# A change to a kernel

A Trainium2 kernel in raw Bass for eight cores. Each change is traced through the code before it is run; then its result is given, and at the end why.

## The inputs

From the reference program:

~~~python
D_MODEL = 1024
BATCH = 8
SEQ = 8192
DEPTH = 1
DEC_BATCH = 16
DEC_SEQ = 32
PAST_LEN = 1024
CHUNK = 64
EPS = 1e-6
D_INNER = 2 * D_MODEL
M_HEAD_DIM = 64
M_HEADS = D_INNER // M_HEAD_DIM
M_GROUPS = 4
M_HPG = M_HEADS // M_GROUPS
D_STATE = 128
CONV_W = 4
CONV_DIM = D_INNER + 2 * M_GROUPS * D_STATE
A_HEADS = 16
A_KV = 4
A_REP = A_HEADS // A_KV
A_HEAD_DIM = 64
A_WIDTH = A_HEADS * A_HEAD_DIM
WINDOW = 128
BAND = WINDOW // CHUNK
ROT_DIM = A_HEAD_DIM // 4
ROPE_THETA = 500000.0
ATTN_ROWS = min(WINDOW, PAST_LEN)
D_FF = 2816
IN_SIZES = (D_INNER, CONV_DIM, M_HEADS, A_WIDTH, A_KV * A_HEAD_DIM, A_KV * A_HEAD_DIM, D_MODEL, D_MODEL)
D_IN_PROJ = sum(IN_SIZES)
IN_SPLITS = tuple(int(s) for s in np.cumsum(IN_SIZES)[:-1])
def setup_inputs(seed: int = 0) -> dict:
    key = jax.random.key(seed)
    ks = iter(jax.random.split(key, 32))
    f32 = jnp.float32
    def nrm(shape, scale):
        return jax.random.normal(next(ks), shape, f32) * scale
    def gain(shape):
        return 1.0 + nrm(shape, 0.02)
    dt_u = jax.random.uniform(next(ks), (DEPTH, M_HEADS), f32)
    dt0 = jnp.exp(dt_u * (math.log(0.1) - math.log(0.001)) + math.log(0.001))
    dt_bias = dt0 + jnp.log(-jnp.expm1(-dt0))
    a_log = jnp.log(jax.random.uniform(next(ks), (DEPTH, M_HEADS), f32, minval=1.0, maxval=16.0))
    return {
        'x_prompt': nrm((BATCH, SEQ, D_MODEL), 1.0),
        'x_sample': nrm((DEC_BATCH, DEC_SEQ, D_MODEL), 1.0),
        'state_conv': nrm((DEPTH, DEC_BATCH, CONV_W - 1, CONV_DIM), 1.0),
        'state_ssm': nrm((DEPTH, DEC_BATCH, M_HEADS, M_HEAD_DIM, D_STATE), 0.1),
        'cache_k': nrm((DEPTH, DEC_BATCH, ATTN_ROWS, A_KV, A_HEAD_DIM), 1.0),
        'cache_v': nrm((DEPTH, DEC_BATCH, ATTN_ROWS, A_KV, A_HEAD_DIM), 1.0),
        'ffn1_pre_g': gain((DEPTH, D_MODEL)),
        'ffn1_w_gu': nrm((DEPTH, D_MODEL, 2 * D_FF), D_MODEL ** -0.5),
        'ffn1_w_down': nrm((DEPTH, D_FF, D_MODEL), D_FF ** -0.5),
        'ffn1_post_g': gain((DEPTH, D_MODEL)),
        'mix_pre_g': gain((DEPTH, D_MODEL)),
        'w_in': nrm((DEPTH, D_MODEL, D_IN_PROJ), D_MODEL ** -0.5),
        'conv_w': nrm((DEPTH, CONV_W, CONV_DIM), CONV_W ** -0.5),
        'conv_b': nrm((DEPTH, CONV_DIM), 0.02),
        'dt_bias': dt_bias,
        'a_log': a_log,
        'd_skip': gain((DEPTH, M_HEADS)),
        'm_norm_g': gain((DEPTH, D_INNER)),
        'attn_sink': nrm((DEPTH, A_HEADS), 1.0),
        'w_br_m': nrm((DEPTH, D_INNER, D_MODEL), D_INNER ** -0.5),
        'w_br_a': nrm((DEPTH, A_WIDTH, D_MODEL), A_WIDTH ** -0.5),
        'w_o': nrm((DEPTH, D_MODEL, D_MODEL), D_MODEL ** -0.5),
        'mix_post_g': gain((DEPTH, D_MODEL)),
        'ffn2_pre_g': gain((DEPTH, D_MODEL)),
        'ffn2_w_gu': nrm((DEPTH, D_MODEL, 2 * D_FF), D_MODEL ** -0.5),
        'ffn2_w_down': nrm((DEPTH, D_FF, D_MODEL), D_FF ** -0.5),
        'ffn2_post_g': gain((DEPTH, D_MODEL)),
    }
~~~

## The kernel

This version passes the check below. Parts that the changes do not touch are left out, as marked.

~~~python
import contextlib
import math
import numpy as np
import ml_dtypes
import concourse.bass as bass
import concourse.mybir as mybir
from concourse.bass_utils import run_bass_kernel_spmd
F32 = mybir.dt.float32
BF16 = mybir.dt.bfloat16
AF = mybir.ActivationFunctionType
ALU = mybir.AluOpType
AX = mybir.AxisListType
P = 128
D = 1024
DFF = 2816
DI = 2048
CONV = 3072
NH = 32
HP = 64
NS = 128
NG = 4
KC = 8
FC = 22
DINP = 8736
EPS = 1e-6
PAST_LEN = 1024
ROT = 16
THETA = 500000.0
OFF_Z, OFF_XBC, OFF_DT, OFF_Q, OFF_K, OFF_V, OFF_GM, OFF_GA = 0, 2048, 5120, 5152, 6176, 6432, 6688, 7712
ENGS = ("pe", "act", "dve", "pool", "sp")
class Buf:
    __slots__ = ("name", "last_w", "readers", "excl")
    def __init__(self, name="", pending=None):
        self.name = name
        self.excl = False
        self.last_w = None
        self.readers = list(pending) if pending else []
# ... lines 38 to 41 left out
class DmaKey:
    def __init__(self, sem, grouped=False):
        self.sem = sem
        self.n = 0
        self.grouped = grouped
PE_GHZ = 2.4
SEM_NS = 70.0
DMA_BPNS = 300.0
CAST_BPNS = 95.0
TABLE_NS = 1400.0
NONPE = {"mix": 0.5}
BOOST = {"ffn": 0.0}
HEAD = {"ringA": 0.3, "ringB": 0.3, "xio": 0.3, "cast": 100.0, "mix": 0.05}
WINDOW = {"cast": 100000, "ringA": 100, "ringB": 100, "xio": 100, "mix": 600, "ffn": 600}
TABS = {
# ... lines 57 to 59 left out
def hpush(h, x):
    h.append(x)
    i = len(h) - 1
    while i > 0:
        p = (i - 1) >> 1
        if h[p] <= x:
            break
        h[i] = h[p]
        i = p
    h[i] = x
# ... lines 70 to 87 left out
def free_elems(ap):
    n = 1
    for d in ap.shape[1:]:
        n *= d
    return n
class Rec:
    def __init__(self, nc):
        self.nc = nc
        self.ops = []
        self.lane = "mix"
        self.cyc = 0
        self.streams = {e: [] for e in ENGS}
        self.sems = {e: nc.alloc_semaphore("sem_" + e) for e in ENGS}
        self.final_keys = []
    def key(self, name, grouped=False):
        self.nk = getattr(self, "nk", 0) + 1
        return DmaKey(self.nc.alloc_semaphore("dk%d_%s" % (self.nk, name)), grouped)
    def op(self, eng, method, reads, writes, *args, key=None, **kwargs):
        o = Op()
        o.eng = eng
        o.fn = (method, args, kwargs)
        o.key = key
        o.is_dma = key is not None
        o.sig = False
        o.count = None
        o.seq = len(self.ops)
        o.lane = self.lane
        o.cyc = self.cyc
        o.users = []
        o.vc = None
        if key is not None:
            key.n += 1
            o.ord = key.n
        deps = {}
        ex = [b for b in reads if b.excl]
        if ex:
            writes = list(writes) + [b for b in ex if b not in writes]
        def add(d, kind):
            if d is o:
                return
            w = d.is_dma or not (d.eng == eng and not o.is_dma and eng == "pe")
            c = deps.get(d.seq)
            if c is None or (w and not c[1]):
                deps[d.seq] = (d, w)
        for b in reads:
            if b.last_w is not None:
                add(b.last_w, "raw")
        for b in writes:
            if b.last_w is not None:
                add(b.last_w, "waw")
            for r in b.readers:
                add(r, "war")
        o.deps = list(deps.values())
        for b in reads:
            b.readers.append(o)
        for b in writes:
            b.last_w = o
            b.readers = []
        self.cost(o)
        self.ops.append(o)
        return o
# ... lines 149 to 167 left out
        src = kw.get("in_", kw.get("in0", out))
# ... lines 169 to 188 left out
    @staticmethod
    def pending(bufs):
        out = {}
        for b in bufs:
            for d in ([b.last_w] if b.last_w is not None else []) + b.readers:
                out[d.seq] = d
        return list(out.values())
# ... lines 196 to 226 left out
        def push(o):
            if pos[o.seq] >= oldest[o.lane] + WINDOW[o.lane]:
                hpush(parked[o.lane], (pos[o.seq], o.seq))
            else:
                hpush(future[o.eng], (o.ready, o.seq))
# ... lines 232 to 326 left out
    def emit(self):
# ... lines 328 to 336 left out
        while left:
            moved = False
            for e in names:
                st = self.streams[e]
                while heads[e] < len(st):
# ... lines 342 to 389 left out
                    moved = True
            assert moved
        for e in ENGS:
            c = 0
            for o in self.streams[e]:
                if o.sig and not o.is_dma:
                    c += 1
                    o.count = c
        sems = self.sems
        def runner(en):
            def f(e):
                for o in self.streams[en]:
# ... lines 402 to 407 left out
                    attach = None
                    if items and not o.is_dma:
                        attach = items.pop(0)
                    for s, v in items:
                        e.wait_ge(s, v)
                    m, a, kw = o.fn
                    ins = getattr(e, m)(*a, **kw)
                    if attach is not None:
                        ins._wait_ge(attach[0], attach[1])
                    if o.is_dma:
                        ins.then_inc(o.key.sem, 16)
                    elif o.sig:
                        ins.then_inc(sems[en], 1)
                if en == "sp":
                    for k in self.final_keys:
                        if k.n > 0:
                            e.wait_ge(k.sem, 16 * k.n)
            return f
        with nc.Block() as blk:
            blk.tensor(runner("pe"))
            blk.scalar(runner("act"))
            blk.vector(runner("dve"))
            blk.gpsimd(runner("pool"))
            blk.sync(runner("sp"))
class TT:
    def __init__(self, ap, nb=1, name=""):
        self.ap = ap
        self.span = None
        self.b = [Buf(name) for _ in range(nb)]
    def renew(self, pending):
        self.b = [Buf("", pending) for _ in self.b]
def prod(xs):
    r = 1
    for x in xs:
        r *= x
    return r
class Blk:
    pass
class Tile:
    pass
class Seq:
    pass
DN_GROUPS = ((0, 8), (8, 8), (16, 6))
NPS_MIX = 4
NXB = 4
VW = 72
def build(n_prompt, NB, n_samp=2, samp_len=32, stages="all"):
    nc = bass.Bass("TRN2", target_bir_lowering=False)
    R = Rec(nc)
    TMAX = 128 * NB
    nt = n_prompt // TMAX
    assert nt * TMAX == n_prompt
    NPOSX = n_prompt + n_samp * samp_len
    def din(name, shape, dt=F32):
        return nc.dram_tensor(name, list(shape), dt, kind="ExternalInput").ap()
    def dout(name, shape, dt=F32):
        return nc.dram_tensor(name, list(shape), dt, kind="ExternalOutput").ap()
    xp = din("xp", [n_prompt, D])
    xs = din("xs", [n_samp * samp_len, D])
    st_conv = din("st_conv", [n_samp, 3, CONV])
    st_ssm = din("st_ssm", [n_samp, DI, NS])
    ck = din("ck", [n_samp, 128, 256])
    cv = din("cv", [n_samp, 128, 256])
    w_gu = [din("w_gu1", [D, 2 * DFF]), din("w_gu2", [D, 2 * DFF])]
    w_dn = [din("w_dn1", [DFF, D]), din("w_dn2", [DFF, D])]
    w_in = din("w_in", [D, DINP])
    w_brm = din("w_brm", [DI, D])
    w_bra = din("w_bra", [D, D])
    w_o = din("w_o", [D, D])
    NPAR = PAR["_n"]
    params_d = din("params", [P, NPAR])
    NCB = CB["_n"]
# ... lines 480 to 483 left out
    conv_p = dout("conv_p", [3, CONV])
    ssm_p = dout("ssm_p", [DI, NS])
    rows_p = min(128, n_prompt)
    k_p = dout("k_p", [rows_p, 256])
    v_p = dout("v_p", [rows_p, 256])
    conv_s = dout("conv_s", [n_samp, 3, CONV])
    ssm_s = dout("ssm_s", [n_samp, DI, NS])
    k_s = dout("k_s", [n_samp * samp_len, 256])
    v_s = dout("v_s", [n_samp * samp_len, 256])
    def out_key(name):
        k = R.key(name)
        R.final_keys.append(k)
        return k
    def sb(name, shape, dt=F32):
        return nc.alloc_sbuf_tensor(name, list(shape), dt)
    def tt(name, shape, dt=F32, nb=1):
        t = sb(name, shape, dt)
        return TT(t[:], nb, name)
    class Arena:
        def __init__(self, name, nbytes):
            self.t = sb(name, [P, nbytes // 2], BF16)
            self.nbytes = nbytes
            self.off = 0
            self.hi = 0
        def carve(self, shape, dt, nb=1, name=""):
            nel = prod(shape[1:])
            esz = 2 if dt == BF16 else 4
            nbytes = (nel * esz + 31) // 32 * 32
            assert self.off + nbytes <= self.nbytes, (name, self.off, nbytes, self.nbytes)
            a = self.t[:, self.off // 2:(self.off + nel * esz) // 2]
            self.off += nbytes
            self.hi = max(self.hi, self.off)
            if dt == F32:
                a = a.bitcast(F32)
            if len(shape) == 3:
                a = a.rearrange("p (a b) -> p a b", b=shape[2])
            elif len(shape) == 4:
                a = a.rearrange("p (a b c) -> p a b c", b=shape[2], c=shape[3])
            t_ = TT(a, nb, name)
            t_.span = (self.off - nbytes, self.off)
            return t_
# ... lines 525 to 529 left out
    def pv(name):
        o, n = PAR[name]
        return par.ap[:, o:o + n]
    def cv_(name):
        o, n = CB[name]
        return cbf.ap[:, o:o + n]
# ... lines 536 to 556 left out
    class PsPool:
        def __init__(self):
            self.banks = []
            for i in range(8):
                t = nc.alloc_psum_tensor("ps%d" % i, [P, 512], F32)
                tb = TT(t[:], 1, "ps%d" % i)
                tb.bf = t[:].bitcast(BF16)
                tb.b[0].excl = True
                tb.home = "mix" if i < NPS_MIX else "ffn"
                self.banks.append(tb)
            self.free = {h: [x for x in self.banks if x.home == h] for h in ("mix", "ffn")}
        def next(self):
            return self.free[R.lane].pop(0)
        def rel(self, *bs):
            for b in bs:
                self.free[b.home].append(b)
    psum = PsPool()
    @contextlib.contextmanager
    def lane(name):
        was = R.lane
        R.lane = name
        yield
        R.lane = was
    SLOT = 4096
    units = {}
    unit_defs = {}
    NCK = 12
    cast_keys = [R.key("cast%d" % i) for i in range(NCK)]
    cast_dummy = [Buf("castd%d" % i) for i in range(NCK)]
    cast_i = [0]
    unit_order = []
    def def_unit(name, n, srcs, grp):
        unit_defs[name] = (n, srcs, grp)
        unit_order.append(name)
    def make_unit(name):
        n, srcs, grp = unit_defs[name]
        d = nc.dram_tensor("wb_" + name, [P, n], BF16, kind="Internal").ap()
        bs = []
        for dv, src in srcs:
            b = Buf(name)
            ci = cast_i[0] % NCK
            cast_i[0] += 1
            with lane("cast"):
                R.op("pool", "dma_start", [], [b, cast_dummy[ci]], out=dv(d), in_=src, key=cast_keys[ci])
            bs.append(b)
        units[name] = (d, bs, n)
    def get_unit(name):
        return units[name]
    def kcview(w, c0, ncols):
        return w.rearrange("(kc p) n -> p kc n", p=P)[:, :, c0:c0 + ncols]
    def v3(k):
        return lambda d: d.rearrange("p (k n) -> p k n", k=k)
    for f in range(2):
        wg = w_gu[f].rearrange("(kc p) (gu x) -> p kc gu x", p=P, gu=2)
        for u in range(11):
            srcs = []
            for gu in range(2):
                srcs.append(((lambda gu: lambda d: d.rearrange("p (kc gu x) -> p kc gu x", kc=KC, gu=2)[:, :, gu, :])(gu),
                             wg[:, :, gu, 2 * u * 128:2 * u * 128 + 256]))
            def_unit("gu%d_%d" % (f, u), KC * 512, srcs, "gu%d" % f)
        wd = w_dn[f].rearrange("(kc p) n -> p kc n", p=P)
        for half in range(2):
            for gi, (k0, nk) in enumerate(DN_GROUPS):
                def_unit("dn%d_%d_%d" % (f, half, gi), nk * 512, [(v3(nk), wd[:, k0:k0 + nk, half * 512:(half + 1) * 512])], "dn%d" % f)
    for u in range(6):
        def_unit("xbc%d" % u, KC * 512, [(v3(KC), kcview(w_in, OFF_XBC + u * 512, 512))], "win_a")
# ... lines 623 to 640 left out
    for u in range(2):
        def_unit("wo%d" % u, KC * 512, [(v3(KC), kcview(w_o, u * 512, 512))], "wo")
    def prepass(seq):
        for name in seq:
            if name not in units:
                make_unit(name)
    def ffn_unit_seq(f):
        s_ = []
        for u in range(11):
            s_.append("gu%d_%d" % (f, u))
        for half in range(2):
            for gi in range(3):
                s_.append("dn%d_%d_%d" % (f, half, gi))
        return s_
    def mix_unit_seq():
        s_ = []
        for u in range(6):
            s_.append("xbc%d" % u)
        s_.append("dtv")
        for u in range(4):
            s_.append("z%d" % u)
        for u in range(2):
            s_.append("q%d" % u)
        s_.append("kdup")
        for u in range(4):
            s_.append(("gm%d" if u % 2 == 0 else "ga%d") % (u // 2))
        for u in range(4):
            s_.append("brm%d" % u)
        for u in range(2):
            s_.append("bra%d" % u)
        for u in range(2):
            s_.append("wo%d" % u)
        return s_
    class WStream:
        def __init__(self, name, nslot):
            self.seq = []
            self.lane = "ring" + name
            self.issued = 0
            self.cons = 0
            self.nslot = nslot
            self.look = nslot - 1
            self.ring = [tt("wslot%s%d" % (name, i), [P, SLOT], BF16) for i in range(nslot)]
            self.keys = [R.key("ring%s%d" % (name, i)) for i in range(nslot)]
        def _issue(self):
            i = self.issued
            d, bs, n = get_unit(self.seq[i])
            slot = self.ring[i % self.nslot]
            with lane(self.lane):
                R.op("sp", "dma_start", bs, slot.b, out=slot.ap[:, 0:n], in_=d, key=self.keys[i % self.nslot])
            self.issued += 1
        def acquire(self, name, hold=0):
            i = self.cons
            assert self.seq[i] == name, (self.seq[i], name)
            while self.issued < min(len(self.seq), i + 1 + self.look - hold):
                self._issue()
            self.cons += 1
            return self.ring[i % self.nslot]
    tiles = []
    prompt = Seq()
    samp = [Seq() for _ in range(n_samp)]
    for t in range(nt):
        tl = Tile()
        tl.blocks = []
        for b in range(NB):
            k = Blk()
            k.n = 128
            k.seq = prompt
            k.pos0 = (t * NB + b) * 128
            k.first = (k.pos0 == 0)
            k.last = (k.pos0 + 128 == n_prompt)
            k.is_samp = False
            tl.blocks.append(k)
        r0 = t * TMAX
        tl.src = xp[r0:r0 + TMAX, :].rearrange("(b p) d -> p b d", p=128)
        tl.dst = yp[r0:r0 + TMAX, :].rearrange("(b p) d -> p b d", p=128)
        tl.runs = [(prompt, 0, TMAX)]
        tl.cscol = r0
        tl.is_samp = False
        tiles.append(tl)
    tl = Tile()
    tl.blocks = []
    for b in range(n_samp):
# ... lines 723 to 725 left out
        k.pos0 = PAST_LEN
        k.first = True
        k.last = True
        k.is_samp = True
        k.sidx = b
        tl.blocks.append(k)
    tl.src = xs.rearrange("(b p) d -> p b d", p=samp_len)
    tl.dst = ys.rearrange("(b p) d -> p b d", p=samp_len)
    tl.runs = [(samp[b], b * samp_len, samp_len) for b in range(n_samp)]
    tl.cscol = n_prompt
    tl.is_samp = True
    tiles.append(tl)
    for tl in tiles:
        c = 0
        for bi, k in enumerate(tl.blocks):
            k.col0 = c
            k.bi = bi
            c += k.n
        tl.T = c
        tl.n = tl.blocks[0].n
        tl.nb = len(tl.blocks)
    prepass(ffn_unit_seq(0) + mix_unit_seq() + ffn_unit_seq(1))
    wsA = WStream("A", 3)
    wsB = WStream("B", 2)
    NBX = max(NB, n_samp)
    x_bufs = [tt("x%d" % i, [P, NBX, D], F32, nb=NBX) for i in range(NXB)]
    x_keys = [R.key("x%d" % i) for i in range(NXB)]
    xst_keys = [out_key("xst%d" % i) for i in range(NXB)]
    xnT = tt("xnT", [P, KC, TMAX], BF16, nb=NBX)
    uT = tt("uT", [P, KC, TMAX], BF16, nb=NBX)
    hT = tt("hT", [P, FC, TMAX], BF16, nb=FC)
    sg = [tt("sg%d" % i, [P, TMAX], F32) for i in range(2)]
    class Scr:
        def __init__(self, nm, width):
            self.junk = tt("junk" + nm, [P, width], BF16)
            self.etmp = tt("etmp" + nm, [P, 512], F32)
            self.stat = [tt("stat%s%d" % (nm, i), [P, 8], F32) for i in range(4)]
            self.i = 0
        def new_stat(self):
            s_ = self.stat[self.i % 4]
            self.i += 1
            return s_
    scrA = Scr("A", 2048)
    scrB = Scr("B", 1024)
    def load_x(ti):
        tl = tiles[ti]
        xb = x_bufs[ti % NXB]
        with lane("xio"):
            R.op("sp", "dma_start", [], xb.b, out=xb.ap[0:tl.n, 0:tl.nb, :], in_=tl.src, key=x_keys[ti % NXB])
    def store_x(ti):
        tl = tiles[ti]
        xb = x_bufs[ti % NXB]
        with lane("xio"):
            R.op("sp", "dma_start", xb.b, [], out=tl.dst, in_=xb.ap[0:tl.n, 0:tl.nb, :], key=xst_keys[ti % NXB])
    def rstd_from(ssq_ap, n, st, col, dim, extra, eps=EPS):
        e2 = float(extra) ** 2
        c = st.ap[0:n, col:col + 1]
        R.op("pool", "tensor_scalar", st.b, st.b, out=c, in0=ssq_ap, scalar1=1.0 / (dim * e2), scalar2=eps / e2, op0=ALU.mult, op1=ALU.add)
        R.op("pool", "tensor_tensor", st.b + dconst.b, st.b, out=c, in0=c, in1=dconst.ap[0:n, 48:49], op=ALU.pow)
    def norm_T(tl, xb, g_ap, dst, scr):
        for k in tl.blocks:
            n = k.n
            st = scr.new_stat()
            junk = scr.junk
            xin = xb.ap[0:n, k.bi, :]
            xbb = [xb.b[k.bi]]
            R.op("act", "activation", xbb, junk.b + st.b, out=junk.ap[0:n, 0:D], in_=xin, func=AF.Square, accum_out=st.ap[0:n, 0:1])
            rstd_from(st.ap[0:n, 0:1], n, st, 1, D, 1.0)
            xn = junk.ap[0:n, 0:1024]
            R.op("act", "activation", xbb + st.b, junk.b, out=xn, in_=xin, func=AF.Copy, scale=st.ap[0:n, 1:2])
            ps = psum.next()
            ptv = ps.bf.rearrange("p (a b) -> p a b", b=128)
            for kc in range(KC):
                R.op("pe", "transpose", junk.b + cbf.b, ps.b, ptv[:, kc, 0:n], junk.ap[0:n, kc * 128:(kc + 1) * 128], ident[0:n, 0:n])
            R.op("dve", "tensor_tensor", ps.b + par.b, [dst.b[k.bi]], out=dst.ap[:, :, k.col0:k.col0 + n], in0=ptv[:, :, 0:n],
                 in1=g_ap.unsqueeze(2).to_broadcast([P, KC, n]), op=ALU.mult)
            psum.rel(ps)
    def post_norm_add(xb, k, accs, g_ap, scale, scr, eps=EPS):
        n = k.n
        st = scr.new_stat()
        junk = scr.junk
        for h in range(2):
            R.op("act", "activation", accs[h].b, junk.b + st.b, out=junk.ap[0:n, h * 512:(h + 1) * 512], in_=accs[h].ap[0:n, :], func=AF.Square,
                 accum_out=st.ap[0:n, h:h + 1])
        R.op("dve", "tensor_tensor", st.b, st.b, out=st.ap[0:n, 2:3], in0=st.ap[0:n, 0:1], in1=st.ap[0:n, 1:2], op=ALU.add)
        rstd_from(st.ap[0:n, 2:3], n, st, 3, D, scale, eps)
        for h in range(2):
            et = scr.etmp
            R.op("dve", "scalar_tensor_tensor", accs[h].b + st.b + par.b, et.b, out=et.ap[0:n, :], in0=accs[h].ap[0:n, :], scalar=st.ap[0:n, 3:4],
                 in1=g_ap[0:n, h * 512:(h + 1) * 512], op0=ALU.mult, op1=ALU.mult)
            xsl = xb.ap[0:n, k.bi, h * 512:(h + 1) * 512]
            R.op("pool", "tensor_tensor", et.b + [xb.b[k.bi]], [xb.b[k.bi]], out=xsl, in0=et.ap[0:n, :], in1=xsl, op=ALU.add)
    def ffn_norm(tl, xb, f):
        norm_T(tl, xb, gpre[f], xnT, scrB)
    def ffn_up(tl, xb, f):
        T = tl.T
        for u in range(11):
            slot = wsB.acquire("gu%d_%d" % (f, u))
            wv = slot.ap.rearrange("p (kc gu jj c) -> p kc gu jj c", kc=KC, gu=2, jj=2)
            for jj in range(2):
                j = 2 * u + jj
                gps = psum.next()
                ups = psum.next()
                for gu, ps in ((0, gps), (1, ups)):
                    for kc in range(KC):
                        R.op("pe", "matmul", slot.b + xnT.b[0:tl.nb], ps.b, ps.ap[:, 0:T], lhsT=wv[:, kc, gu, jj, :], rhs=xnT.ap[:, kc, 0:T],
                             start=(kc == 0), stop=(kc == KC - 1))
                s = sg[j % 2]
                R.op("act", "activation", gps.b, s.b, out=s.ap[:, 0:T], in_=gps.ap[:, 0:T], func=AF.Tanh, scale=0.5)
                R.op("dve", "scalar_tensor_tensor", gps.b + s.b, s.b, out=s.ap[:, 0:T], in0=s.ap[:, 0:T], scalar=1.0, in1=gps.ap[:, 0:T],
                     op0=ALU.add, op1=ALU.mult)
                R.op("dve", "scalar_tensor_tensor", ups.b + s.b, [hT.b[j]], out=hT.ap[:, j, 0:T], in0=s.ap[:, 0:T], scalar=0.5, in1=ups.ap[:, 0:T],
                     op0=ALU.mult, op1=ALU.mult)
                psum.rel(gps, ups)
    def ffn_down(tl, xb, f):
        accs = [[psum.next() for _ in tl.blocks] for _ in range(2)]
        for half in range(2):
            for gi, (k0, nk) in enumerate(DN_GROUPS):
                slot = wsB.acquire("dn%d_%d_%d" % (f, half, gi))
                wv = slot.ap[:, 0:nk * 512].rearrange("p (k n) -> p k n", k=nk)
                for kk in range(nk):
                    kc = k0 + kk
                    for k in tl.blocks:
                        R.op("pe", "matmul", slot.b + [hT.b[kc]], accs[half][k.bi].b, accs[half][k.bi].ap[0:k.n, :],
                             lhsT=hT.ap[:, kc, k.col0:k.col0 + k.n], rhs=wv[:, kk, :], start=(kc == 0), stop=(kc == FC - 1))
        for k in tl.blocks:
            a2 = [accs[0][k.bi], accs[1][k.bi]]
            post_norm_add(xb, k, a2, gpost[f], 0.5, scrB)
            psum.rel(*a2)
    do_mix = stages in ("all", "mix")
    if do_mix:
        for si, s in enumerate([prompt] + samp):
            s.halo = tt("halo%d" % si, [P, 24, 3], F32)
        hbufs = [(tt("hTa", [P, DI], F32, nb=4), tt("hTa_bf", [P, DI], BF16, nb=4))]
        prompt.h, prompt.hbf = hbufs[0]
        for i, s in enumerate(samp):
            s.h, s.hbf = hbufs[0]
        kT_all = tt("kT_all", [P, 4, (NB + 1) * 128], BF16, nb=NB + 1)
        v_all = tt("v_all", [P, NB + 1, 4, VW], BF16, nb=NB + 1)
        R.op("pool", "memset", [], prompt.halo.b, prompt.halo.ap, 0.0)
        R.op("pool", "memset", [], prompt.h.b, prompt.h.ap, 0.0)
        R.op("pool", "memset", [], prompt.hbf.b, prompt.hbf.ap, 0.0)
        R.op("pool", "memset", [], v_all.b, v_all.ap, 1.0)
        mx = Arena("mx", MX_BYTES[NB])
        ymT = mx.carve([P, 16, TMAX], BF16, nb=NBX, name="ymT")
        PREW = max(3 + TMAX, n_samp * (3 + samp_len))
        pre = [mx.carve([P, PREW], F32, name="pre") for _ in range(2)]
        acc = [mx.carve([P, TMAX], F32, name="acc") for _ in range(2)]
        xc = [mx.carve([P, TMAX], BF16, name="xc") for _ in range(2)]
        xh_tok = mx.carve([P, NBX, DI], BF16, nb=NBX, name="xh_tok")
        B_tok = mx.carve([P, NBX, 512], BF16, nb=NBX, name="B_tok")
        BT = mx.carve([P, 4, TMAX], BF16, name="BT")
        CT = mx.carve([P, 4, TMAX], BF16, name="CT")
        dtw = mx.carve([P, NBX, 32], F32, nb=NBX, name="dtw")
        dtA = mx.carve([P, NBX, 32], BF16, nb=NBX, name="dtA")
        base = mx.off
        zs = mx.carve([P, NBX, DI], BF16, nb=NBX, name="zs")
        xdt = mx.carve([P, 1024], BF16, nb=2, name="xdt")
        xdtw = mx.carve([P, 1024], BF16, nb=2, name="xdtw")
        rhs1 = [mx.carve([P, 8, 128], BF16, name="rhs1") for _ in range(2)]
        xd = mx.carve([P, 1024], BF16, nb=2, name="xd")
        Eb = [mx.carve([P, 8, 128], BF16, name="E") for _ in range(2)]
        Gm = [mx.carve([P, 8, 128], BF16, name="G") for _ in range(2)]
        cbm = mx.carve([P, 4, 128], BF16, name="cbm")
        t1 = [mx.carve([P, 512], F32, name="t1") for _ in range(1)] * 2
        t2 = [mx.carve([P, 512], F32, name="t2") for _ in range(2)]
        eacs = mx.carve([P, 64], F32, name="eacs")
        SSDB = [zs, xdt, xdtw] + rhs1 + [xd] + Eb + Gm + [cbm, t1[0]] + t2 + [eacs]
        yg = tt("yg", [P, DI], F32, nb=4)
        yn = scrA.junk
        hstage_ap = yg.ap.rearrange("p (c n) -> p c n", n=128)
        kvout0 = scrA.etmp.ap[:, 0:256], scrA.etmp.b
        kvout1 = scrA.etmp.ap[:, 256:512], scrA.etmp.b
        cs = tt("cs_sb", [P, 2, TMAX], F32)
        mx.off = base
        gates = [mx.carve([P, 8, TMAX], BF16, nb=8, name="gate%d" % i) for i in range(2)]
        qT = mx.carve([P, 8, TMAX], BF16, nb=8, name="qT")
        attnT = mx.carve([P, 8, TMAX], BF16, nb=NBX, name="attnT")
        rt1 = [mx.carve([P, TMAX], F32, name="rt1") for _ in range(2)]
        rt2 = [mx.carve([P, TMAX], F32, name="rt2") for _ in range(2)]
        qb = [mx.carve([P, TMAX], BF16, name="qb") for _ in range(2)]
        den = [mx.carve([P, 8], F32, name="den") for _ in range(2)]
        mid_ = mx.off
        mixf = mx.carve([P, 8, TMAX], F32, nb=8, name="mixf")
        mx.off = mid_
        PT = [mx.carve([P, 4, 128], BF16, name="PT") for _ in range(4)]
        attn_tok = [mx.carve([P, 1024], BF16, name="attn_tok") for _ in range(2)]
        mx.off = base
        krot_f = mx.carve([P, 4, 128], F32, name="krot_f")
        bt = rt1
        mixedT = qT
        ATTB = [krot_f, qT, attnT] + rt1 + rt2 + qb + den + PT + attn_tok
        arena_all = SSDB + ATTB + gates + [mixf]
        cs_key = R.key("cs")
        misc_keys = {}
        def misc_out(name, reads, **kw):
            k = out_key("o_" + name)
            R.op("sp", "dma_start", reads, [], key=k, **kw)
        def enter(to):
            was = [(t_.span, t_.b) for t_ in arena_all]
            for t_ in to:
                lo, hi = t_.span
                t_.renew(Rec.pending([b for (l, h), bs in was if l < hi and lo < h for b in bs]))
        def bc3(ap2, a, b_):
            return ap2.unsqueeze(2).to_broadcast([ap2.shape[0], a, b_])
        def bcm(ap2, a, b_):
            return ap2.unsqueeze(1).to_broadcast([ap2.shape[0], a, b_])
        def lkey(nm):
            return R.key(nm)
        def load_halo(k):
            s = k.seq
            for r in range(3):
                R.op("sp", "dma_start", [], s.halo.b, out=s.halo.ap[:, :, r], in_=st_conv[k.sidx, r].rearrange("(c p) -> p c", p=P),
                     key=lkey("lh%d_%d" % (k.sidx, r)), allow_slow_non_contiguous=True)
        def load_seq_state_ssm(k):
            s = k.seq
            b = k.sidx
            R.op("sp", "dma_start", [], yg.b, out=hstage_ap, in_=st_ssm[b].rearrange("(c p) n -> p c n", p=P), key=lkey("ls%d" % b))
            for c4 in range(4):
                ps = psum.next()
                pv4 = ps.ap.rearrange("p (a b) -> p a b", b=128)
                for cc in range(4):
                    c = c4 * 4 + cc
                    R.op("pe", "transpose", [yg.b[c4]] + par.b, ps.b, pv4[:, cc, :], hstage_ap[:, c, :], identf)
                R.op("act", "activation", ps.b, [s.h.b[c4]], out=s.h.ap[:, c4 * 512:(c4 + 1) * 512], in_=ps.ap, func=AF.Copy)
                R.op("dve", "tensor_scalar", ps.b, [s.hbf.b[c4]], out=s.hbf.ap[:, c4 * 512:(c4 + 1) * 512], in0=ps.ap, scalar1=1.0, scalar2=None, op0=ALU.mult)
                psum.rel(ps)
        def load_seq_state_kv(k):
            b = k.sidx
            ckf = rt1[b % 2]
            cvf = rt2[b % 2]
            assert TMAX >= 256
            R.op("sp", "dma_start", [], ckf.b, out=ckf.ap[:, 0:256], in_=ck[b], key=lkey("lk%d" % b))
            R.op("sp", "dma_start", [], cvf.b, out=cvf.ap[:, 0:256], in_=cv[b], key=lkey("lv%d" % b))
            kd = attn_tok[b % 2]
            kdv = kd.ap[:, 0:512].rearrange("p (j t c) -> p j t c", j=4, t=2)
            for dd in range(2):
                R.op("dve", "tensor_copy", ckf.b, kd.b, out=kdv[:, :, dd, :], in_=ckf.ap[:, 0:256].rearrange("p (j c) -> p j c", c=64))
            ps = psum.next()
            ptv = ps.bf.rearrange("p (a b) -> p a b", b=128)
            for j in range(4):
                R.op("pe", "transpose", kd.b + cbf.b, ps.b, ptv[:, j, :], kd.ap[:, j * 128:(j + 1) * 128], ident)
            R.op("act", "activation", ps.b, [kT_all.b[0]], out=kT_all.ap[:, :, 0:128], in_=ptv[:, 0:4, :], func=AF.Copy)
            psum.rel(ps)
            R.op("act", "activation", cvf.b, [v_all.b[0]], out=v_all.ap[:, 0, :, 0:64], in_=cvf.ap[:, 0:256].rearrange("p (j c) -> p j c", c=64),
                 func=AF.Copy)
        def store_seq_state(k):
# ... lines 973 to 990 left out
        def m1_xbc(tl):
            T = tl.T
# ... lines 993 to 997 left out
            def views(c):
                pr = pre[c % 2]
                prv = pr.ap[:, 0:nruns * W3].rearrange("p (r w) -> p r w", w=W3)
                ac = acc[c % 2]
                acv = ac.ap[:, 0:T].rearrange("p (r w) -> p r w", w=ln)
                if c < 16:
                    dap, dbufs = xc[c % 2].ap[:, 0:T], xc[c % 2].b
                elif c < 20:
                    dap, dbufs = BT.ap[:, c - 16, 0:T], BT.b
                else:
                    dap, dbufs = CT.ap[:, c - 20, 0:T], CT.b
                return pr, prv, ac, acv, dap, dbufs
# ... lines 1010 to 1028 left out
            def s2(c):
                pr, prv, ac, acv, dap, dbufs = views(c)
                for j in range(3):
                    R.op("dve", "scalar_tensor_tensor", pr.b + par.b + ac.b, ac.b, out=acv, in0=prv[:, :, j:j + ln],
                         scalar=convw[:, c * 4 + j:c * 4 + j + 1], in1=acv, op0=ALU.mult, op1=ALU.add)
                R.op("act", "activation", ac.b + par.b, dbufs, out=dap, in_=ac.ap[:, 0:T], func=AF.Silu)
# ... lines 1035 to 1092 left out
        def m3_ssd(tl, k, mid=None):
            L = k.n
# ... lines 1095 to 1112 left out
            def stA(g):
                r1 = rhs1[g % 2]
                E = Eb[g % 2]
# ... lines 1116 to 1136 left out
            def stB(g):
                E = Eb[g % 2]
                G_ = Gm[g % 2]
# ... lines 1140 to 1157 left out
            def stC(g):
                S_ps = psum.next()
                R.op("pe", "matmul", [B_tok.b[bi], xdtw.b[g % 2]], S_ps.b, S_ps.ap[:, :], lhsT=B_tok.ap[0:L, bi, g * 128:(g + 1) * 128],
                     rhs=xdtw.ap[0:L, (g % 2) * 512:(g % 2 + 1) * 512], start=True, stop=True)
                hsl = s.h.ap[:, g * 512:(g + 1) * 512]
                R.op("pool", "tensor_tensor", [s.h.b[g]] + eacs.b, [s.h.b[g]], out=v3_(hsl), in0=v3_(hsl), in1=bc3(decay[:, 8 * g:8 * g + 8], 8, 64), op=ALU.mult)
                R.op("dve", "tensor_tensor", [s.h.b[g]] + S_ps.b, [s.h.b[g]], out=hsl, in0=S_ps.ap[:, :], in1=hsl, op=ALU.add)
                psum.rel(S_ps)
                R.op("act", "activation", [s.h.b[g]], [s.hbf.b[g]], out=s.hbf.ap[:, g * 512:(g + 1) * 512], in_=hsl, func=AF.Copy)
# ... lines 1167 to 1174 left out
        def m3_norm(tl, k):
            L = k.n
# ... lines 1177 to 1191 left out
        def rope(ps, T, i, dst_ap, dst_bufs, kout_j=None):
            q_b = qb[i % 2]
            a1 = rt1[i % 2]
            a2 = rt2[i % 2]
            R.op("act", "activation", ps.b, q_b.b, out=q_b.ap[:, 0:T], in_=ps.ap[:, 0:T], func=AF.Copy)
            sw = psum.next()
            R.op("pe", "matmul", q_b.b + cbf.b, sw.b, sw.ap[:, 0:T], lhsT=rm, rhs=q_b.ap[:, 0:T], start=True, stop=True)
            R.op("dve", "tensor_tensor", ps.b + cs.b, a1.b, out=a1.ap[:, 0:T], in0=ps.ap[:, 0:T], in1=cs.ap[:, 0, 0:T], op=ALU.mult)
            R.op("dve", "tensor_tensor", sw.b + cs.b, a2.b, out=a2.ap[:, 0:T], in0=sw.ap[:, 0:T], in1=cs.ap[:, 1, 0:T], op=ALU.mult)
            psum.rel(sw)
            return a1, a2
        def m4_qkv(tl):
            T = tl.T
# ... lines 1205 to 1317 left out
        def m4_save_prev(tl):
            if tl.is_samp:
                return
            R.op("act", "activation", [kT_all.b[NB]], [kT_all.b[0]], out=kT_all.ap[:, :, 0:128], in_=kT_all.ap[:, :, NB * 128:(NB + 1) * 128], func=AF.Copy)
            R.op("pool", "tensor_copy", [v_all.b[NB]], [v_all.b[0]], out=v_all.ap[:, 0, :, :], in_=v_all.ap[:, NB, :, :])
        def m5_gates(tl):
            T = tl.T
# ... lines 1325 to 1337 left out
        def m5_merge(tl, xb):
            T = tl.T
# ... lines 1340 to 1352 left out
            for u in range(2):
# ... lines 1354 to 1367 left out
                yield
            slots = [wsA.acquire("wo%d" % half, half) for half in range(2)]
            for k in tl.blocks:
                a2 = [psum.next(), psum.next()]
                for half in range(2):
                    wv = slots[half].ap.rearrange("p (k n) -> p k n", k=KC)
                    for kc in range(KC):
                        R.op("pe", "matmul", slots[half].b + [mixedT.b[kc]], a2[half].b, a2[half].ap[0:k.n, :],
                             lhsT=mixedT.ap[:, kc, k.col0:k.col0 + k.n], rhs=wv[:, kc, :], start=(kc == 0), stop=(kc == KC - 1))
                post_norm_add(xb, k, a2, gpost["m"], 1.0, scrA, 4.0 * EPS)
                psum.rel(*a2)
        def front(tl, xb):
            norm_T(tl, xb, gpre["m"], uT, scrA)
            for k in tl.blocks:
                if k.is_samp:
                    load_halo(k)
            yield
            for _ in m1_xbc(tl):
                yield
        def middle(tl):
# ... lines 1388 to 1390 left out
            for k in tl.blocks:
                if k.is_samp:
                    load_seq_state_ssm(k)
                if k.is_samp or k.last:
                    if pk is not None:
                        m3_norm(tl, pk)
                    m3_ssd(tl, k)
                    m3_norm(tl, k)
                    pk = None
                else:
                    m3_ssd(tl, k, (lambda q: lambda: m3_norm(tl, q))(pk) if pk is not None else None)
                    pk = k
                if k.last:
                    store_seq_state(k)
            if pk is not None:
                m3_norm(tl, pk)
        def back(tl):
            enter(ATTB)
            m4_qkv(tl)
            for k in tl.blocks:
                if k.is_samp:
                    load_seq_state_kv(k)
                m4_attn(tl, k)
            m4_save_prev(tl)
            enter(gates + [mixf])
            m5_gates(tl)
    NT = len(tiles)
    FRONT = ["xbc%d" % u for u in range(6)]
    MERGE = ["brm0", "brm1", "brm2", "brm3", "bra0", "bra1", "wo0", "wo1"]
    MIDDLE = ["dtv", "z0", "z1", "z2", "z3", "q0", "q1", "kdup", "gm0", "ga0", "gm1", "ga1"]
    wsA.seq += FRONT
    for t in range(NT):
        wsA.seq += MIDDLE
        for i in range(6):
            if t + 1 < NT:
                wsA.seq.append(FRONT[i])
            wsA.seq.append(MERGE[i])
        wsA.seq += MERGE[6:]
    ffns = [(0, 0)]
    for t in range(NT):
        if t + 1 < NT:
            ffns.append((t + 1, 0))
        if t > 0:
            ffns.append((t - 1, 1))
    ffns.append((NT - 1, 1))
    for t, f in ffns:
        wsB.seq += ffn_unit_seq(f)
    fi = [0]
    normed = set()
    def run_norm(i):
        if i < len(ffns) and i not in normed:
            normed.add(i)
            t, f = ffns[i]
            ffn_norm(tiles[t], x_bufs[t % NXB], f)
    mixed = [-1]
    def run_ffn(t, f):
        i = fi[0]
        assert ffns[i] == (t, f)
        with lane("ffn"):
            run_norm(i)
            xb = x_bufs[t % NXB]
            ffn_up(tiles[t], xb, f)
            if i + 1 < len(ffns) and (ffns[i + 1][1] == 0 or mixed[0] >= ffns[i + 1][0]):
                run_norm(i + 1)
            ffn_down(tiles[t], xb, f)
        fi[0] += 1
    def run(*gens):
        live = list(gens)
        while live:
            for g in list(live):
                if next(g, True):
                    live.remove(g)
    R.cyc = -1
    load_x(0)
    load_x(1)
    run_ffn(0, 0)
    run(front(tiles[0], x_bufs[0]))
    for t in range(NT):
        R.cyc = t
        if t + 2 < NT:
            load_x(t + 2)
        if t + 1 < NT:
            run_ffn(t + 1, 0)
        if t > 0:
            run_ffn(t - 1, 1)
            store_x(t - 1)
        middle(tiles[t])
        back(tiles[t])
        mg = m5_merge(tiles[t], x_bufs[t % NXB])
        if t + 1 < NT:
            fr = front(tiles[t + 1], x_bufs[(t + 1) % NXB])
            next(fr)
            run(fr, mg)
        else:
            run(mg)
        mixed[0] = t
    R.cyc = NT
    run_ffn(NT - 1, 1)
    store_x(NT - 1)
    R.emit()
    return nc
MX_BYTES = {2: 62208, 4: 150 * 1024}
def _layout(entries):
    d = {}
    o = 0
    for name, n in entries:
        d[name] = (o, n)
        o += n
    d["_n"] = o
    return d
PAR = _layout([("gpre1", 8), ("gpre2", 8), ("gmix", 8), ("gmn", 16), ("convw", 96), ("convb", 24),
               ("gpost1", 1024), ("gpost2", 1024), ("gpostm", 1024), ("dtb", 32), ("alog", 32), ("dskip", 32),
               ("sink", 16), ("identf", 128), ("negcol", 2)])
CB = _layout([("ident", 128), ("tri", 128), ("trs", 128), ("ones", 128), ("rm", 128)])
def pack_params(inp):
    a = np.zeros((P, PAR["_n"]), np.float32)
    def put(name, v):
        o, n = PAR[name]
        a[:, o:o + n] = v
    def chunked(v):
        return np.asarray(v, np.float32).reshape(-1, P).T
    def bc(v):
        return np.broadcast_to(np.asarray(v, np.float32).reshape(1, -1), (P, np.asarray(v).size))
# ... lines 1514 to 1535 left out
    def put(name, v):
        o, n = CB[name]
        a[:, o:o + n] = v.reshape(P, n)
# ... lines 1539 to 1565 left out
N_CORES = 8
NB_DEFAULT = 2
# ... lines 1568 to 1573 left out
    cs = np.stack([np.concatenate([cos_t, cos_t[:, n_prompt:]], axis=1), np.concatenate([sin_t, sin_t[:, n_prompt:]], axis=1)], axis=1)
    cs = np.ascontiguousarray(cs, dtype=np.float32)
# ... lines 1576 to 1607 left out
def kernel(**inputs):
    n_prompt = int(np.asarray(inputs["x_prompt"]).shape[1])
    n_cores = int(np.asarray(inputs["x_prompt"]).shape[0])
    nc = build(n_prompt, NB_DEFAULT)
    maps = make_in_maps(inputs, n_prompt, n_cores)
    res = run_bass_kernel_spmd(nc, maps, core_ids=list(range(n_cores)))
    return gather(res.results, n_prompt, n_cores)
~~~

## The check

Each version is built for the chip and then run in the instruction-level simulator with its race detector on. The run must end, and the outputs must be finite and agree with the reference within bounds. A version can fail by a data race, a semaphore race, a deadlock, NaN or inf, wrong values, a read of memory that it has not written, or a refusal by the build. The simulator fills memory that was never written with NaN and refuses most reads of bytes that still belong to an earlier tile.

## Change 1, to the kernel above

~~~diff
--- before.py
+++ after.py
@@ -450,6 +450,7 @@
 DN_GROUPS = ((0, 8), (8, 8), (16, 6))
 NPS_MIX = 4
 NXB = 4
+PRO = 9
 VW = 72
 def build(n_prompt, NB, n_samp=2, samp_len=32, stages="all"):
     nc = bass.Bass("TRN2", target_bir_lowering=False)
@@ -671,6 +672,23 @@
         for u in range(2):
             s_.append("wo%d" % u)
         return s_
+    res = {}
+    def make_resident(name, slot):
+        n, srcs, grp = unit_defs[name]
+        d = nc.dram_tensor("wb_" + name, [P, n], BF16, kind="Internal").ap()
+        for dv, src in srcs:
+            ci = cast_i[0] % NCK
+            cast_i[0] += 1
+            with lane("cast"):
+                R.op("pool", "dma_start", [], slot.b + [cast_dummy[ci]], out=dv(slot.ap[:, 0:n]), in_=src, key=cast_keys[ci])
+        res[name] = slot
+        units[name] = (d, [Buf(name)], n)
+    def keep_resident(name):
+        d, bs, n = units[name]
+        with lane("xio"):
+            R.op("sp", "dma_start", res[name].b, bs, out=d, in_=res[name].ap[:, 0:n], key=R.key("keep%d" % len(kept)))
+        kept.append(name)
+    kept = []
     class WStream:
         def __init__(self, name, nslot):
             self.seq = []
@@ -744,20 +762,26 @@
         tl.T = c
         tl.n = tl.blocks[0].n
         tl.nb = len(tl.blocks)
-    prepass(ffn_unit_seq(0) + mix_unit_seq() + ffn_unit_seq(1))
     wsA = WStream("A", 3)
     wsB = WStream("B", 2)
     NBX = max(NB, n_samp)
+    NPRO = min(PRO, nt)
+    mx = Arena("mx", MX_BYTES[NB])
+    static = []
+    def cv_tt(name, shape, dt=F32, nb=1):
+        t = mx.carve(shape, dt, nb, name)
+        static.append(t)
+        return t
     x_bufs = [tt("x%d" % i, [P, NBX, D], F32, nb=NBX) for i in range(NXB)]
     x_keys = [R.key("x%d" % i) for i in range(NXB)]
     xst_keys = [out_key("xst%d" % i) for i in range(NXB)]
     xnT = tt("xnT", [P, KC, TMAX], BF16, nb=NBX)
-    uT = tt("uT", [P, KC, TMAX], BF16, nb=NBX)
+    uT = cv_tt("uT", [P, KC, TMAX], BF16, nb=NBX)
     hT = tt("hT", [P, FC, TMAX], BF16, nb=FC)
     sg = [tt("sg%d" % i, [P, TMAX], F32) for i in range(2)]
     class Scr:
-        def __init__(self, nm, width):
-            self.junk = tt("junk" + nm, [P, width], BF16)
+        def __init__(self, nm, width, mk):
+            self.junk = mk("junk" + nm, [P, width], BF16)
             self.etmp = tt("etmp" + nm, [P, 512], F32)
             self.stat = [tt("stat%s%d" % (nm, i), [P, 8], F32) for i in range(4)]
             self.i = 0
@@ -765,21 +789,41 @@
             s_ = self.stat[self.i % 4]
             self.i += 1
             return s_
-    scrA = Scr("A", 2048)
-    scrB = Scr("B", 1024)
+    scrA = Scr("A", 2048, cv_tt)
+    scrB = Scr("B", 1024, tt)
+    x1_d = nc.dram_tensor("x1_d", [NPRO * TMAX, D], F32, kind="Internal").ap()
+    x1_keys = [R.key("x1s%d" % i) for i in range(NXB)]
+    x1_done = {}
     def load_x(ti):
         tl = tiles[ti]
         xb = x_bufs[ti % NXB]
+        src = tl.src
+        rd = []
+        if ti in x1_done:
+            src, rd = x1_done[ti]
         with lane("xio"):
-            R.op("sp", "dma_start", [], xb.b, out=xb.ap[0:tl.n, 0:tl.nb, :], in_=tl.src, key=x_keys[ti % NXB])
+            R.op("sp", "dma_start", rd, xb.b, out=xb.ap[0:tl.n, 0:tl.nb, :], in_=src, key=x_keys[ti % NXB])
+    def spill_x(ti):
+        xb = x_bufs[ti % NXB]
+        dst = x1_d[ti * TMAX:(ti + 1) * TMAX, :].rearrange("(b p) d -> p b d", p=128)
+        b = Buf("x1")
+        with lane("xio"):
+            R.op("sp", "dma_start", xb.b, [b], out=dst, in_=xb.ap, key=x1_keys[ti % NXB])
+        x1_done[ti] = (dst, [b])
     def store_x(ti):
         tl = tiles[ti]
         xb = x_bufs[ti % NXB]
         with lane("xio"):
             R.op("sp", "dma_start", xb.b, [], out=tl.dst, in_=xb.ap[0:tl.n, 0:tl.nb, :], key=xst_keys[ti % NXB])
+    pro = [False]
     def rstd_from(ssq_ap, n, st, col, dim, extra, eps=EPS):
         e2 = float(extra) ** 2
         c = st.ap[0:n, col:col + 1]
+        if pro[0]:
+            R.op("dve", "tensor_scalar", st.b, st.b, out=c, in0=ssq_ap, scalar1=1.0 / (dim * e2), scalar2=eps / e2, op0=ALU.mult, op1=ALU.add)
+            R.op("act", "activation", st.b, st.b, out=c, in_=c, func=AF.Sqrt)
+            R.op("dve", "reciprocal", st.b, st.b, out=c, in_=c)
+            return
         R.op("pool", "tensor_scalar", st.b, st.b, out=c, in0=ssq_ap, scalar1=1.0 / (dim * e2), scalar2=eps / e2, op0=ALU.mult, op1=ALU.add)
         R.op("pool", "tensor_tensor", st.b + dconst.b, st.b, out=c, in0=c, in1=dconst.ap[0:n, 48:49], op=ALU.pow)
     def norm_T(tl, xb, g_ap, dst, scr):
@@ -814,13 +858,15 @@
             R.op("dve", "scalar_tensor_tensor", accs[h].b + st.b + par.b, et.b, out=et.ap[0:n, :], in0=accs[h].ap[0:n, :], scalar=st.ap[0:n, 3:4],
                  in1=g_ap[0:n, h * 512:(h + 1) * 512], op0=ALU.mult, op1=ALU.mult)
             xsl = xb.ap[0:n, k.bi, h * 512:(h + 1) * 512]
-            R.op("pool", "tensor_tensor", et.b + [xb.b[k.bi]], [xb.b[k.bi]], out=xsl, in0=et.ap[0:n, :], in1=xsl, op=ALU.add)
+            R.op("dve" if pro[0] else "pool", "tensor_tensor", et.b + [xb.b[k.bi]], [xb.b[k.bi]], out=xsl, in0=et.ap[0:n, :], in1=xsl, op=ALU.add)
+    def ffn_w(name):
+        return res[name] if pro[0] else wsB.acquire(name)
     def ffn_norm(tl, xb, f):
         norm_T(tl, xb, gpre[f], xnT, scrB)
     def ffn_up(tl, xb, f):
         T = tl.T
         for u in range(11):
-            slot = wsB.acquire("gu%d_%d" % (f, u))
+            slot = ffn_w("gu%d_%d" % (f, u))
             wv = slot.ap.rearrange("p (kc gu jj c) -> p kc gu jj c", kc=KC, gu=2, jj=2)
             for jj in range(2):
                 j = 2 * u + jj
@@ -841,7 +887,7 @@
         accs = [[psum.next() for _ in tl.blocks] for _ in range(2)]
         for half in range(2):
             for gi, (k0, nk) in enumerate(DN_GROUPS):
-                slot = wsB.acquire("dn%d_%d_%d" % (f, half, gi))
+                slot = ffn_w("dn%d_%d_%d" % (f, half, gi))
                 wv = slot.ap[:, 0:nk * 512].rearrange("p (k n) -> p k n", k=nk)
                 for kk in range(nk):
                     kc = k0 + kk
@@ -856,17 +902,14 @@
     if do_mix:
         for si, s in enumerate([prompt] + samp):
             s.halo = tt("halo%d" % si, [P, 24, 3], F32)
-        hbufs = [(tt("hTa", [P, DI], F32, nb=4), tt("hTa_bf", [P, DI], BF16, nb=4))]
+        hbufs = [(cv_tt("hTa", [P, DI], F32, nb=4), cv_tt("hTa_bf", [P, DI], BF16, nb=4))]
         prompt.h, prompt.hbf = hbufs[0]
         for i, s in enumerate(samp):
             s.h, s.hbf = hbufs[0]
-        kT_all = tt("kT_all", [P, 4, (NB + 1) * 128], BF16, nb=NB + 1)
-        v_all = tt("v_all", [P, NB + 1, 4, VW], BF16, nb=NB + 1)
-        R.op("pool", "memset", [], prompt.halo.b, prompt.halo.ap, 0.0)
-        R.op("pool", "memset", [], prompt.h.b, prompt.h.ap, 0.0)
-        R.op("pool", "memset", [], prompt.hbf.b, prompt.hbf.ap, 0.0)
-        R.op("pool", "memset", [], v_all.b, v_all.ap, 1.0)
-        mx = Arena("mx", MX_BYTES[NB])
+        kT_all = cv_tt("kT_all", [P, 4, (NB + 1) * 128], BF16, nb=NB + 1)
+        v_all = cv_tt("v_all", [P, NB + 1, 4, VW], BF16, nb=NB + 1)
+        YG = cv_tt("yg", [P, DI], F32, nb=4)
+        CS = cv_tt("cs_sb", [P, 2, TMAX], F32)
         ymT = mx.carve([P, 16, TMAX], BF16, nb=NBX, name="ymT")
         PREW = max(3 + TMAX, n_samp * (3 + samp_len))
         pre = [mx.carve([P, PREW], F32, name="pre") for _ in range(2)]
@@ -891,12 +934,12 @@
         t2 = [mx.carve([P, 512], F32, name="t2") for _ in range(2)]
         eacs = mx.carve([P, 64], F32, name="eacs")
         SSDB = [zs, xdt, xdtw] + rhs1 + [xd] + Eb + Gm + [cbm, t1[0]] + t2 + [eacs]
-        yg = tt("yg", [P, DI], F32, nb=4)
+        yg = YG
         yn = scrA.junk
         hstage_ap = yg.ap.rearrange("p (c n) -> p c n", n=128)
         kvout0 = scrA.etmp.ap[:, 0:256], scrA.etmp.b
         kvout1 = scrA.etmp.ap[:, 256:512], scrA.etmp.b
-        cs = tt("cs_sb", [P, 2, TMAX], F32)
+        cs = CS
         mx.off = base
         gates = [mx.carve([P, 8, TMAX], BF16, nb=8, name="gate%d" % i) for i in range(2)]
         qT = mx.carve([P, 8, TMAX], BF16, nb=8, name="qT")
@@ -916,6 +959,7 @@
         mixedT = qT
         ATTB = [krot_f, qT, attnT] + rt1 + rt2 + qb + den + PT + attn_tok
         arena_all = SSDB + ATTB + gates + [mixf]
+        static += [ymT] + pre + acc + xc + [xh_tok, B_tok, BT, CT, dtw, dtA]
         cs_key = R.key("cs")
         misc_keys = {}
         def misc_out(name, reads, **kw):
@@ -1426,14 +1470,14 @@
                 wsA.seq.append(FRONT[i])
             wsA.seq.append(MERGE[i])
         wsA.seq += MERGE[6:]
-    ffns = [(0, 0)]
+    ffns = [(t, 0) for t in range(NPRO)]
     for t in range(NT):
-        if t + 1 < NT:
+        if NPRO <= t + 1 < NT:
             ffns.append((t + 1, 0))
         if t > 0:
             ffns.append((t - 1, 1))
     ffns.append((NT - 1, 1))
-    for t, f in ffns:
+    for t, f in ffns[NPRO:]:
         wsB.seq += ffn_unit_seq(f)
     fi = [0]
     normed = set()
@@ -1460,16 +1504,54 @@
             for g in list(live):
                 if next(g, True):
                     live.remove(g)
+    slots = wsA.ring + wsB.ring
+    off = 0
+    for name in ffn_unit_seq(0):
+        n = unit_defs[name][0]
+        if len(res) < len(slots):
+            slot = slots[len(res)]
+        else:
+            assert off + 2 * n <= mx.nbytes
+            slot = TT(mx.t[:, off // 2:off // 2 + n], 1, name)
+            slot.span = (off, off + 2 * n)
+            off += 2 * n
+        make_resident(name, slot)
+    prepass(mix_unit_seq() + ffn_unit_seq(1))
+    pro[0] = True
+    R.cyc = -NPRO
+    load_x(0)
+    if NPRO > 1:
+        load_x(1)
+    for t in range(NPRO):
+        R.cyc = t - NPRO
+        if t + 2 < NPRO:
+            load_x(t + 2)
+        run_ffn(t, 0)
+        spill_x(t)
+        if t >= 1:
+            for name in ffn_unit_seq(0)[(t - 1) * 3:t * 3]:
+                keep_resident(name)
+    for name in ffn_unit_seq(0):
+        if name not in kept:
+            keep_resident(name)
+    pro[0] = False
     R.cyc = -1
+    over = [(r_.span, r_.b) for r_ in res.values() if r_.span]
+    for t_ in static + arena_all:
+        lo, hi = t_.span
+        t_.renew(Rec.pending([b for (l, h), bs in over if l < hi and lo < h for b in bs]))
+    R.op("pool", "memset", [], prompt.halo.b, prompt.halo.ap, 0.0)
+    R.op("pool", "memset", [], prompt.h.b, prompt.h.ap, 0.0)
+    R.op("pool", "memset", [], prompt.hbf.b, prompt.hbf.ap, 0.0)
+    R.op("pool", "memset", [], v_all.b, v_all.ap, 1.0)
     load_x(0)
     load_x(1)
-    run_ffn(0, 0)
     run(front(tiles[0], x_bufs[0]))
     for t in range(NT):
         R.cyc = t
         if t + 2 < NT:
             load_x(t + 2)
-        if t + 1 < NT:
+        if NPRO <= t + 1 < NT:
             run_ffn(t + 1, 0)
         if t > 0:
             run_ffn(t - 1, 1)
@@ -1489,7 +1571,7 @@
     store_x(NT - 1)
     R.emit()
     return nc
-MX_BYTES = {2: 62208, 4: 150 * 1024}
+MX_BYTES = {2: 62208 + 35520, 4: 150 * 1024}
 def _layout(entries):
     d = {}
     o = 0
~~~

### Trace

1. The diff, in order.
 - `PRO = 9`.
 - `make_resident` and `keep_resident`: pool cast DMAs into SBUF slots, sp DMAs from the slots to `wb_*`.
 - The early `prepass` is removed and `mx` is created early; `cv_tt` carves from it, registering in `static`. `uT` and `junkA` move into the arena.
 - `x1_d`, `x1_keys`, `spill_x`; `load_x` may read `x1_d`.
 - `rstd_from` and the residual add change engine while `pro[0]` holds.
 - `ffn_w` chooses a resident slot or `wsB`.
 - `hTa`, `hTa_bf`, `kT_all`, `v_all`, `yg`, `cs_sb` are carved; four memsets move.
 - `ffns` and `wsB.seq` are reordered; a prologue and a renewal of arena buffers are added.
 - `MX_BYTES` grows by 35520.

2. Arena space, in bytes. The new carves are uT 8·256·2=4096, junkA 4096, hTa 8192, hTa_bf 4096, kT_all 4·384·2=3072, v_all 3·4·72·2=1728, yg 8192, cs 2·256·4=2048. The sum is 35520, all multiples of 32, exactly the growth. These tensors left separate allocations, so the SBUF total does not grow.

3. Resident space. `ffn_unit_seq(0)` has 17 units: 11 gu of 4096 elements, then 4096, 4096, 3072 twice. Five go to ring slots (gu0 to gu4). The arena takes 6 gu = 49152 bytes and two dn halves of 22528 = 45056, in all 94208. The limit is 62208+35520=97728, so `assert off + 2 * n <= mx.nbytes` holds.

4. Views. A 3072-element resident is read as `slot.ap[:, 0:nk * 512]` with nk=6, exactly 3072. A gu resident is read as `(kc gu jj c)` = 8·2·2·128 = 4096, and its cast destination is `(kc gu x)` = 8·2·256 with `gu` selected; x = jj·128+c, so the layouts agree. A cast from fp32 to bf16 is issued from pool, the queue on which the Trainium skill allows DMA casts.

5. Can two casts on one semaphore meet? A gu unit has two DMAs, both writing `slot.b` and a `cast_dummy[ci]`. The second waits for the first by WAW. The 13th cast reuses key 0 and writes `cast_dummy[0]`, so it waits for the first cast. `prepass` continues the same counter. Each wait of 16·ord has one meaning.

6. Does a reader see a resident before it lands? The `ffn_up` matmul lists `slot.b`; its `last_w` is the second cast, which waited for the first. Covered.

7. Keeps. At t=1 units 0:3 are kept, at t=2 3:6, at t=6 15:18 gives the last two; the mop-up loop finds none. Each keep reads `res[name].b`, writes the Buf in `units[name]`, and has its own key. `_issue` reads that Buf, and its write to a ring slot takes WAR on the keep and on the matmuls. `wsA` first acquires in `front`, `wsB` in cycle 1, both recorded after the keeps. No later key shares these semaphores. About 21 semaphores are added; those visible before are short of the 256 on the core, of which some are reserved.

8. Tile flow in the prologue. nt = 8192/256 = 32, NPRO = 9, NT = 33. Loads 0 and 1 precede t=0, which loads 2; `run_ffn(0,0)` norms tile 1, already loaded. At t=2, `load_x(4)` writes buffer 0 after `spill_x(0)` read it, by WAR. At t=8 nothing loads. `spill_x(4)` shares `x1_keys[0]` with spill 0, but it reads what load 4 wrote, and load 4 waited for spill 0. `xb.ap` is [128,2,1024], as is `dst`.

9. Are the reloads ordered? After the prologue `load_x(0)` finds `x1_done[0]`, reads Buf b whose last writer is the spill, and writes buffer 0 after spill 8. Tiles 0 to 8 all reload from `x1_d`; tile 9 loads `xp`.

10. FFN order. After the nine prologue entries, `ffns[9]` is (0,1). At i=8 the early norm needs `mixed[0] >= 0`; it is -1, so it is skipped. Cycle 1 runs (0,1), matching `fi`=9. Next is (1,1), and `mixed[0]`=0 stops its early norm. At cycle 7, `run_ffn(6,1)` is followed by (9,0), whose norm runs early: `load_x(9)` was recorded at the top of cycle 7 into buffer 1, after `store_x(5)` in cycle 6. Cycle 8 runs (9,0), then (7,1), as built. At the end (32,0) comes in cycle 31, (30,1) and (31,1) follow, then (32,1). `wsB.seq` skips the first nine, which never acquire.

11. The overlay. Do the static tiles wait for the weights they overwrite? `over` holds span and buffers of the twelve arena residents; each `static + arena_all` tile is renewed with overlapping writers and readers. Spans are bytes on both sides. Carved tiles checked against the lists: `cv_tt` gives uT, junkA, hTa, hTa_bf, kT_all, v_all, yg, cs; the line `static +=` gives ymT through dtA; SSDB, ATTB, gates and mixf give the rest, with `t1[0]` serving both entries. None is missing. uT at 0..4096 overlaps gu0_5 at 0..8192, so its first write waits for cast, matmuls and keep.

12. Could an old Buf list survive the renewal? `kvout0` and `kvout1` keep `scrA.etmp.b`, and `etmp` still comes from `tt`, with no span. `yn`, `mixedT`, `prompt.h` and `s.hbf` are TT objects and `bt` is a list of them, read through `.b` later. `hstage_ap` is only an address. A later `enter` collects from the renewed buffers, so pending entries pass on.

13. Memsets. h, hbf, halo and v_all are set after renewal and before `front(tiles[0])`. The prologue uses scrB, xnT, hT, sg, x and PSUM, none carved. No earlier printed operation touches a carved tile.

14. The new arithmetic. tensor_scalar on dve, Sqrt on act, reciprocal on dve, all on one fp32 `st` column in SBUF. With extra 0.5 it gives 1/sqrt(4·(ms+eps)) = 0.5·rstd, as the power form. The Trainium skill recommends a VectorE reciprocal and Sqrt over Rsqrt; the Sqrt error measured there is tens of ULP, lost under bf16. Each step lists `st.b` as read and written, and `add` requires a wait for every non-PE same-engine pair, so the stale-scalar hazard is covered. The dve residual add has both inputs at partition 0 and updates `xsl` exactly in place.

15. Scheduling. `cost` and `schedule` are partly left out, and so is `TABS`; whether an entry for Sqrt is needed cannot be read. Negative `cyc` occurred before as -1. Every printed dependency points to an earlier record, so no cycle appears.

16. Weighing. Nothing printed fails. The riskiest access is the static tiles' overwriting of resident weights still being read by matmuls and keep DMAs; `t_.renew(Rec.pending(...))` over `static + arena_all` closes it. The remaining doubt is the unseen scheduler and cost table. The forecast is a pass.

Verdict before the run: it passes the check (chance of passing: 84 in 100).

### Result

The version passed the check.

## Why change 1 passed

A near version failed with a semaphore race:

~~~text
SemaphoreRace: Pool (I-91379) waits for semaphore $120 dk16_keep2 >= 32, which can be met by SP (I-97114) (incremented it to 16), SP (I-97124) (incremented it to 32) and also by SP (I-97136) (incremented it to 48), SP (I-97140) (incremented it to 64): on hardware the wait may pass after either.
~~~

From that version to this one:

~~~diff
--- before.py
+++ after.py
@@ -687,7 +687,6 @@
         d, bs, n = units[name]
         with lane("xio"):
-            R.op("sp", "dma_start", res[name].b, bs, out=d, in_=res[name].ap[:, 0:n], key=keep_keys[len(kept) % 4])
+            R.op("sp", "dma_start", res[name].b, bs, out=d, in_=res[name].ap[:, 0:n], key=R.key("keep%d" % len(kept)))
         kept.append(name)
-    keep_keys = [R.key("keep%d" % i) for i in range(4)]
     kept = []
     class WStream:
~~~

The most fragile place is the set of 17 write-backs in `keep_resident`. They are SP DMAs that read different residents and write different `wb_*` tensors, so no dependency orders one after another. Issue order on SP does not order their completion: the Trainium skill says completion is not FIFO per issuing engine, and warns against in-flight DMAs sharing a semaphore.

The line `key=R.key("keep%d" % len(kept))` gives each write-back a semaphore that is incremented once, so a wait for 16 has one meaning.

The near version used `keep_keys[len(kept) % 4]`. Its third key then served keeps 2, 6, 10 and 14, which matches the message's four SP increments to 16, 32, 48 and 64. A wait for 32 means keep 6, `gu0_6`, at arena bytes 8192 to 16384. That is exactly the span of `hTa`, so the Pool wait is likely that of the memset of `prompt.h`; the message does not name the operation. Keeps 10 and 14 could supply the count instead. The rule comes from the message and the skill page.

The keys that the change's DMAs still reuse are ordered: casts by `cast_dummy[ci]`, spills because spill 4 reads what load 4 wrote after spill 0, and loads because each writes the buffer that the load before it on that key wrote.

The trace in hindsight. The forecast was right, and step 7 decided it: each keep "has its own key" and "No later key shares these semaphores". Steps 5 and 8 did the same for the cast and spill keys. Step 14 is false in one detail: "all on one fp32 `st` column" does not hold, since `in0=ssq_ap` is column 0 in `norm_T` and column 2 in `post_norm_add`, while the result `c` is column 1 or 3. The recounted sums 35520, 94208, 21 semaphores and 12 arena residents stand. Step 15 rested on left-out scheduler and table lines; the pass settles that doubt for the simulator, while a chip is not run. Step 16 ranked `renew` as the riskiest access, but the near version failed on the keep keys.

To carry over. When a change adds DMAs that share a completion semaphore by an index modulo a small number, check that each reuse is ordered, for instance by a buffer dependency, after every wait for a lower count or after the increments which that wait counted. Being issued from one queue does not order them.
